# A change to a kernel

A Trainium2 kernel in Tile for eight cores. Each change is traced through the code before it is run; then its result is given, and at the end why.

## The inputs

From the reference program:

~~~python
D_MODEL = 1024
BATCH = 1
SEQ = 256
DEPTH = 2
N_MIXERS = 2
N_CONV_LAYERS = (DEPTH + N_MIXERS - 1) // N_MIXERS
N_ATTN_LAYERS = DEPTH // N_MIXERS
CONV_WIDTH = 3
N_HEADS = 16
N_KV_HEADS = 4
HEAD_DIM = D_MODEL // N_HEADS
GROUP = N_HEADS // N_KV_HEADS
WINDOW = 128
BLOCK = 128
NEG_INF = -1e30
N_BUCKETS = 32
MAX_DISTANCE = 128
PEER_HEADS = 8
N_KEYS = 128
N_EXPERTS = N_KEYS * N_KEYS
PEER_TOPK = 16
QUERY_DIM = 256
SUB_DIM = QUERY_DIM // 2
PEER_CHUNK = 128
RMS_EPS = 1e-6
kernel_name = "hybrid_conv_swa_peer_encoder"
_drawn_inputs = setup_float32
def setup_float32(seed: int = 0) -> dict:
    key = jax.random.key(0)
    ks = jax.random.split(key, 20)
    D = D_MODEL
    nrm = lambda k, shape, scale: jax.random.normal(k, shape, jnp.float32) * scale
    qkv_cols = (N_HEADS + 2 * N_KV_HEADS) * HEAD_DIM
    return {
        "x": nrm(ks[0], (BATCH, SEQ, D), 1.0),
        "conv_norm_g": 1.0 + nrm(ks[1], (N_CONV_LAYERS, D), 0.02),
        "conv_w_in": nrm(ks[2], (N_CONV_LAYERS, D, 3 * D), D ** -0.5),
        "conv_w": nrm(ks[3], (N_CONV_LAYERS, CONV_WIDTH, D), CONV_WIDTH ** -0.5),
        "conv_w_out": nrm(ks[4], (N_CONV_LAYERS, D, D), D ** -0.5),
        "attn_norm_g": 1.0 + nrm(ks[5], (N_ATTN_LAYERS, D), 0.02),
        "attn_w_qkv": nrm(ks[6], (N_ATTN_LAYERS, D, qkv_cols), D ** -0.5),
        "attn_sink": nrm(ks[7], (N_ATTN_LAYERS, N_HEADS), 0.5),
        "attn_w_o": nrm(ks[8], (N_ATTN_LAYERS, N_HEADS * HEAD_DIM, D), (N_HEADS * HEAD_DIM) ** -0.5),
        "rel_bias": nrm(ks[9], (N_BUCKETS, N_HEADS), 0.1),
        "ffn_norm_g": 1.0 + nrm(ks[10], (DEPTH, D), 0.02),
        "peer_w_q": nrm(ks[11], (DEPTH, D, PEER_HEADS * QUERY_DIM), D ** -0.5),
        "peer_subkeys": nrm(ks[12], (DEPTH, PEER_HEADS, 2, N_KEYS, SUB_DIM), SUB_DIM ** -0.5),
        "peer_u": nrm(ks[13], (DEPTH, N_EXPERTS, D), D ** -0.5),
        "peer_v": nrm(ks[14], (DEPTH, N_EXPERTS, D), D ** -0.5),
        "final_norm_g": 1.0 + nrm(ks[15], (D,), 0.02),
    }
def setup_float32(seed=0):
    import zlib
    import numpy as np
    out = dict(_drawn_inputs(seed))
    spreads = {}
    factors = {'attn_norm_g': 8.0,
     'attn_sink': 8.0,
     'rel_bias': 7.997,
     'ffn_norm_g': 8.0,
     'peer_w_q': 3.693,
     'peer_subkeys': 3.701,
     'peer_u': 4.061,
     'peer_v': 3.651,
     'final_norm_g': 2.877}
    for name, (base, spread) in spreads.items():
        noise = np.random.default_rng([zlib.crc32(name.encode()), seed]).standard_normal(out[name].shape)
        drawn = base * np.exp(spread * noise) if base else spread * noise
        out[name] = __import__('jax').numpy.asarray(drawn.astype(out[name].dtype))
    for name, factor in factors.items():
        out[name] = (out[name] * factor).astype(out[name].dtype)
    return out
def setup_inputs():
    return {k: jnp.asarray(v).astype(jnp.bfloat16) for k, v in setup_float32(0).items()}
~~~

## The kernel

This version passes the check below. Parts that the changes do not touch are left out, as marked.

~~~python
import numpy as np
import ml_dtypes
import concourse.bass as bass
from concourse import mybir
from concourse.kernels.custom_comms import mesh
F32 = mybir.dt.float32
F16 = mybir.dt.float16
BF = mybir.dt.bfloat16
U32 = mybir.dt.uint32
I32 = mybir.dt.int32
A = mybir.AluOpType
AF = mybir.ActivationFunctionType
AX = mybir.AxisListType.X
RG = [list(range(8))]
EIGHT = ("core_a", "core_b", "hbm")
EPS = 1e-6
# ... lines 17 to 23 stand in the diff
        "conv_w": (None, None, EIGHT),
        "rel_bias": (None, EIGHT),
        "attn_sink": (None, EIGHT),
        "peer_u": (None, EIGHT, None),
        "peer_v": (None, EIGHT, None),
    }
def bias_onehot():
    t = np.zeros((33, 512), np.float32)
# ... lines 32 to 40 left out
def kernel(tc, ins, outs):
    nc = tc.nc
    V, S, P, T = nc.vector, nc.scalar, nc.gpsimd, nc.tensor
    out = outs[0]
    import contextlib
    stack = contextlib.ExitStack()
    with stack:
        cp = stack.enter_context(tc.sbuf_pool(name="const", bufs=1))
        wp = stack.enter_context(tc.sbuf_pool(name="wts", bufs=1))
        ap_ = stack.enter_context(tc.sbuf_pool(name="act", bufs=1))
        sp = stack.enter_context(tc.sbuf_pool(name="small", bufs=1))
        ps = stack.enter_context(tc.psum_pool(name="psum", bufs=2))
# ... lines 53 to 59 stand in the diff
                tc.add_manual_dep(d.ins, chain[-DEPTH].ins.name, sync_dep, reason="bulk load pacing")
            chain.append(d)
        xnat = ap_.tile([128, 2, 1024], BF, name="xnat", tag="gsnd")
# ... lines 63 to 75 stand in the diff
            )
        xown = ap_.tile([32, 1024], BF, name="xown", tag="xa")
        nc.sync.dma_start(out=xown[:], in_=ins["x"][0, bass.ds(pid * 32, 32), :])
        io_i = cp.tile([128, 128], I32, name="io_i")
        P.iota(io_i[:], pattern=[[1, 128]], base=0, channel_multiplier=0)
        io_p = cp.tile([128, 1], I32, name="io_p")
        P.iota(io_p[:], pattern=[[0, 1]], base=0, channel_multiplier=1)
        io_f = cp.tile([128, 128], F32, name="io_f")
        V.tensor_copy(io_f[:], io_i[:])
        io_pf = cp.tile([128, 1], F32, name="io_pf")
        V.tensor_copy(io_pf[:], io_p[:])
        idf = cp.tile([128, 128], F32, name="idf")
        V.tensor_scalar(idf[:], io_f[:], io_pf[:, 0:1], None, A.is_equal)
        io_r = cp.tile([128, 1], F32, name="io_r")
        V.tensor_scalar(io_r[:], io_pf[:], -1.0, 127.0, A.mult, A.add)
        idr = cp.tile([128, 128], BF, name="idr")
        V.tensor_scalar(idr[:], io_f[:], io_r[:, 0:1], None, A.is_equal)
        idb = cp.tile([128, 128], BF, name="idb")
        V.tensor_copy(idb[:], idf[:])
# ... lines 95 to 101 stand in the diff
        P.tensor_copy(iorep[:], io_f[:, :].unsqueeze(2).to_broadcast([128, 128, 8]))
        gall = cp.tile([128, 48], F32, name="gall")
        gps = ps.tile([128, 1024], BF, name="gps", tag="tr")
# ... lines 105 to 134 stand in the diff
            V.tensor_copy(rsb[:], rsA[:, a : a + 1].to_broadcast([128, 128]))
            T.matmul(rb_ps[:, a * 128 : a * 128 + 128], rsb[:], idf[:], start=True, stop=True)
        phA = ap_.tile([128, 1794], F32, name="phA", tag="grcv")
        RB, cv, gb, yv, RB2, zc = (phA[:, 256 * j : 256 * j + 256] for j in range(6))
        zp = phA[:, 1536:1794]
        V.tensor_copy(RB, rb_ps[:, 0:256])
        xh = ap_.tile([128, 2, 8, 256], F16, name="xh", tag="ah")
        for half in range(2):
            tp = ps.tile([128, 4, 256], BF, name="tp", tag="tr")
            for kk in range(4):
                k = half * 4 + kk
                for a in range(2):
                    T.transpose(tp[:, kk, a * 128 : a * 128 + 128], xnat[:, a, k * 128 : k * 128 + 128], idb[:])
            for kk in range(4):
                k = half * 4 + kk
                S.activation(xh[:, 0, k, :], tp[:, kk, :], AF.Copy, scale=g_conv[:, k : k + 1])
                V.scalar_tensor_tensor(xh[:, 1, k, :], tp[:, kk, :], g_conv[:, k : k + 1], xh[:, 0, k, :], A.mult, A.subtract)
        x0T = ap_.tile([128, 8, 32], F32, name="x0T", tag="xr", bufs=2)
        xo_ps = ps.tile([128, 8, 32], BF, name="xo_ps", tag="tr")
# ... lines 154 to 284 stand in the diff
            for hh in range(2):
                for pp in range(2):
                    for hl in range(npass):
                        for hq in range(4):
                            m = (4 * hh + hq) * 2 + pp
                            T.matmul(
                                sc[32 * hq : 32 * hq + 32, hh, pp, :], qs[:, m, hl, :], skT[:, m, :],
                                start=(hl == 0), stop=(hl == npass - 1), tile_position=(0, 32 * hq),
                            )
            scs = sp.tile([128, 2, 2, 128], F32, name="scs")
            for hh in range(2):
                S.copy(scs[:, hh], sc[:, hh])
            sv = sp.tile([128, 2, 2, 16], F32, name="sv")
            si = sp.tile([128, 2, 2, 16], U32, name="si")
            for hh in range(2):
                for pp in range(2):
                    s_ = scs[:, hh, pp, :]
                    s2 = sp.tile([128, 128], F32, name="s2")
                    V.max(sv[:, hh, pp, 0:8], s_)
                    V.match_replace(s2[:], sv[:, hh, pp, 0:8], s_, NEG)
                    V.max(sv[:, hh, pp, 8:16], s2[:])
                    V.max_index(si[:, hh, pp, 0:8], sv[:, hh, pp, 0:8], s_)
                    V.max_index(si[:, hh, pp, 8:16], sv[:, hh, pp, 8:16], s2[:])
            sir = sp.tile([128, 2, 16, 2, 16], F16, name="sir")
            for pp in range(2):
                P.tensor_copy(sir[:, pp], si[:, :, pp, :].rearrange("p h a -> p a h").unsqueeze(3).to_broadcast([128, 16, 2, 16]))
            tv = sp.tile([128, 2, 16], F32, name="tv")
            po = sp.tile([128, 2, 16], U32, name="pos")
            for hh in range(2):
                cand = sp.tile([128, 16, 16], F32, name="cand", tag="sq")
                V.tensor_tensor(
                    cand[:], sv[:, hh, 0, :].unsqueeze(2).to_broadcast([128, 16, 16]),
                    sv[:, hh, 1, :].unsqueeze(1).to_broadcast([128, 16, 16]), A.add,
                )
                cf = cand[:].rearrange("p a b -> p (a b)")
                c2 = sp.tile([128, 256], F32, name="c2", tag="xn")
                V.max(tv[:, hh, 0:8], cf)
                V.match_replace(c2[:], tv[:, hh, 0:8], cf, NEG)
                V.max(tv[:, hh, 8:16], c2[:])
                V.max_index(po[:, hh, 0:8], tv[:, hh, 0:8], cf)
                V.max_index(po[:, hh, 8:16], tv[:, hh, 8:16], c2[:])
            sel = sp.tile([128, 3, 32], F16, name="sel")
# ... lines 327 to 333 stand in the diff
            V.tensor_scalar(pa[:, 1, :], pv, 15, None, A.bitwise_and)
            paf = sp.tile([128, 2, 32], F16, name="paf")
            V.tensor_copy(paf[:], pa[:])
            eq = sp.tile([128, 2, 16, 32], F16, name="eq")
            for pp in range(2):
                V.tensor_tensor(eq[:, pp], paf[:, pp, :].unsqueeze(1).to_broadcast([128, 16, 32]), io16[:], A.is_equal)
            V.tensor_tensor(eq[:], eq[:], sir[:].rearrange("p q a h k -> p q a (h k)"), A.mult)
            for w in (8, 4, 2):
                V.tensor_tensor(eq[:, :, 0:w], eq[:, :, 0:w], eq[:, :, w : 2 * w], A.add)
            V.tensor_tensor(sel[:, 0:2, :], eq[:, :, 0], eq[:, :, 1], A.add)
            zs = sp.tile([128, 2], F32, name="zs")
            V.tensor_reduce(zs[:], ee[:], AX, A.add)
            rz = sp.tile([128, 2], F32, name="rz")
            V.reciprocal(rz[:], zs[:])
            V.tensor_tensor(sel[:, 2, :].rearrange("p (h k) -> p h k", h=2), ee[:], rz[:].unsqueeze(2).to_broadcast([128, 2, 16]), A.mult)
            selh = sp.tile([128, 3, 32], F16, name="selh")
            V.transpose(selh[:].rearrange("p a b -> p (a b)"), sel[:].rearrange("p a b -> p (a b)"))
            oh = ap_.tile([128, 2, 2, 128, 8], F16, name="oh", tag="ah")
            gsnd = ap_.tile([128, 2, 128, 16], F16, name="gsnd", tag="gsnd")
            grcv = ap_.tile([128, 2, 8, 256], F16, name="grcv", tag="grcv")
            for c in range(4):
                t0, t1 = c * 8, c * 8 + 8
                bc = lambda q: selh[:, q, t0:t1].unsqueeze(1).to_broadcast([128, 128, 8])
                ohi, ohj = oh[:, c % 2, 0], oh[:, c % 2, 1]
                V.tensor_tensor(ohi, iorep[:], bc(0), A.is_equal)
# ... lines 359 to 365 stand in the diff
                    tb0 = (t0 + 4 * c2_) % 16
                    S.copy(gsnd[:, c // 2, :, tb0 : tb0 + 4], gps_[:].rearrange("p t i -> p i t"))
                if c % 2 == 1:
                    hf = c // 2
# ... lines 370 to 426 stand in the diff
        nc.sync.dma_start(out=w_a[:, :, 0:128], in_=wqkv[:, bass.ds(pid * 128, 128)].rearrange("(k p) c -> p k c", p=128))
        for dup in range(2):
            nc.sync.dma_start(
                out=w_a[:, :, 128 + 64 * dup : 192 + 64 * dup],
                in_=wqkv[:, bass.ds(hb * 64 + 1024, 64)].rearrange("(k p) c -> p k c", p=128),
            )
        nc.sync.dma_start(out=w_a[:, :, 256:320], in_=wqkv[:, bass.ds(hb * 64 + 1280, 64)].rearrange("(k p) c -> p k c", p=128))
        rbx = cp.tile([33, 2], BF, name="rbx")
        V.memset(rbx[:], 1.0)
        nc.sync.dma_start(out=rbx[0:32, :], in_=ins["rel_bias"][:, :])
        ohb = sp.tile([33, 512], BF, name="ohb", tag="scs")
        nc.sync.dma_start(out=ohb[:], in_=nc.inline_tensor(bias_onehot(), name="bias_onehot")[:, :])
        snk = cp.tile([128, 2], BF, name="snk")
        nc.sync.dma_start(out=snk[:], in_=ins["attn_sink"][:, :].to_broadcast([128, 2]))
        snf = cp.tile([128, 2, 2], F32, name="snf")
        V.tensor_copy(snf[:], snk[:].unsqueeze(2).to_broadcast([128, 2, 2]))
        tb_ps = ps.tile([2, 512], F32, name="tb_ps", tag="mm")
        T.matmul(tb_ps[:], rbx[:], ohb[:], start=True, stop=True)
        tb = sp.tile([2, 512], BF, name="tb", tag="eq")
        V.tensor_copy(tb[:], tb_ps[:])
        tbd = dp.tile([2, 512], BF, name="tbd")
        nc.sync.dma_start(out=tbd[:, :], in_=tb[:])
        bt = cp.tile([128, 2, 2, 256], BF, name="bt")
        for q in range(2):
            base = tbd[:, :]
            src = bass.AP(base.tensor, base.offset + 128 - 128 * q, [[1, 128], [512, 2], [1, 256]])
            nc.sync.dma_start(out=bt[:, :, q, :], in_=src)
# ... lines 454 to 532 stand in the diff
~~~

## The check

Each version is built for the chip and then run in the instruction-level simulator with its race detector on. The run must end, and the outputs must be finite and agree with the reference within bounds. A version can fail by a data race, a semaphore race, a deadlock, NaN or inf, wrong values, a read of memory that it has not written, or a refusal by the build. The simulator fills memory that was never written with NaN and refuses most reads of bytes that still belong to an earlier tile. Tile gives a tile its slot at its first write; tiles of one tag take their slots in the order in which the code first writes them, while other ready work may be reordered; a deadlock over slots is found when the kernel is built.

## Change 1, to the kernel above

~~~diff
--- before.py
+++ after.py
@@ -17,7 +17,6 @@
 NEG = -3.0e38
 DEPTH = 4
 GROUPS_P = ((0, 4), (4, 8))
-GROUPS_V = ((0, 4), (4, 6), (6, 8))
 BUCKET_STARTS = [0, 1, 2, 3, 4, 5, 6, 7, 8, 12, 16, 23, 32, 46, 64, 91]
 def input_shard_spec():
     return {
@@ -53,7 +52,12 @@
         dp = stack.enter_context(tc.tile_pool(name="dram", bufs=1, space=bass.MemoryType.DRAM))
         pid = nc.sync.partition_id()
         sync_dep = mybir.DependencyInfo(mybir.DependencyClass.Sync, mybir.DependencyReason.DATA)
+        order_dep = mybir.DependencyInfo(mybir.DependencyClass.NoSync, mybir.DependencyReason.SCHED_ONLY)
         chain = []
+        def order(inst, prev):
+            if prev is not None:
+                tc.add_manual_dep(inst.ins, prev.ins.name, order_dep, reason="stream order")
+            return inst
         def bulk(dst, src):
             d = nc.sync.dma_start(out=dst, in_=src)
             if len(chain) >= DEPTH:
@@ -63,13 +67,13 @@
         for a in range(2):
             nc.sync.dma_start(out=xnat[:, a, :], in_=ins["x"][0, 128 * a : 128 * a + 128, :])
         grow = cp.tile([48, 128], BF, name="grow")
-        nc.gpsimd.dma_start(out=grow[0:8, :], in_=ins["conv_norm_g"][0, :].rearrange("(a p) -> a p", p=128))
-        nc.gpsimd.dma_start(out=grow[8:24, :], in_=ins["ffn_norm_g"][:, :].rearrange("l (a p) -> (l a) p", p=128))
-        nc.gpsimd.dma_start(out=grow[24:32, :], in_=ins["attn_norm_g"][0, :].rearrange("(a p) -> a p", p=128))
-        nc.gpsimd.dma_start(out=grow[32:40, :], in_=ins["final_norm_g"][:].rearrange("(a p) -> a p", p=128))
-        nc.gpsimd.dma_start(out=grow[40:43, :], in_=ins["conv_w"][0, :, :])
+        nc.scalar.dma_start(out=grow[0:8, :], in_=ins["conv_norm_g"][0, :].rearrange("(a p) -> a p", p=128))
+        nc.scalar.dma_start(out=grow[8:24, :], in_=ins["ffn_norm_g"][:, :].rearrange("l (a p) -> (l a) p", p=128))
+        nc.scalar.dma_start(out=grow[24:32, :], in_=ins["attn_norm_g"][0, :].rearrange("(a p) -> a p", p=128))
+        nc.scalar.dma_start(out=grow[32:40, :], in_=ins["final_norm_g"][:].rearrange("(a p) -> a p", p=128))
+        nc.scalar.dma_start(out=grow[40:43, :], in_=ins["conv_w"][0, :, :])
         w_in = wp.tile([128, 8, 3, 128], BF, name="w_in", tag="w_a")
-        for g in (0, 1, 2):
+        for g in (1, 2, 0):
             nc.sync.dma_start(
                 out=w_in[:, :, g, :],
                 in_=ins["conv_w_in"][0, :, bass.ds(pid * 128 + g * 1024, 128)].rearrange("(k p) c -> p k c", p=128),
@@ -95,7 +99,11 @@
         idh = cp.tile([128, 128], F16, name="idh")
         V.tensor_copy(idh[:], idf[:])
         ones = cp.tile([128, 128], F32, name="ones")
-        V.memset(ones[:], 1.0)
+        V.memset(ones[:], 1.0 / 1024)
+        mhalf = cp.tile([128, 32], F32, name="mhalf")
+        V.memset(mhalf[:], -0.5)
+        euler = cp.tile([128, 32], F32, name="euler")
+        V.memset(euler[:], 2.718281828459045)
         iorep = cp.tile([128, 128, 8], F16, name="iorep")
         io16 = cp.tile([128, 16, 32], F16, name="io16")
         P.tensor_copy(io16[:], io_f[:, 0:16].unsqueeze(2).to_broadcast([128, 16, 32]))
@@ -105,30 +113,18 @@
         T.transpose(gps[:, 0:43], grow[0:43, :], idb[0:43, 0:43])
         V.tensor_copy(gall[:, 0:43], gps[:, 0:43])
         g_conv, g_ffn, g_attn, g_fin, cw = gall[:, 0:8], (gall[:, 8:16], gall[:, 16:24]), gall[:, 24:32], gall[:, 32:40], gall[:, 40:43]
-        def newton(dst, m, n, name):
-            ii = sp.tile([128, n], I32, name="nw_i", tag=f"nwi{n}")
-            V.tensor_scalar(ii[:].bitcast(U32), m.bitcast(U32), 1, None, A.logical_shift_right)
-            y = sp.tile([128, n], I32, name="nw_y", tag=f"nwy{n}")
-            V.tensor_scalar(y[:], ii[:], -1.0, float(0x5F1FFFF9), A.mult, A.add)
-            yf = y[:].bitcast(F32)
-            t = sp.tile([128, n], F32, name="nw_t", tag=f"nwt{n}")
-            y1 = sp.tile([128, n], F32, name="nw_y1", tag=f"nwy1{n}")
-            c = -0.703952253
-            V.tensor_tensor(t[:], yf, yf, A.mult)
-            V.tensor_tensor(t[:], t[:], m, A.mult)
-            V.scalar_tensor_tensor(y1[:], t[:], 2.38924456, yf, A.subtract, A.mult)
-            V.tensor_tensor(t[:], y1[:], y1[:], A.mult)
-            V.tensor_tensor(t[:], t[:], m, A.mult)
-            V.tensor_scalar(t[:], t[:], -0.5 * c * c * c, 1.5 * c, A.mult, A.add)
-            V.tensor_tensor(dst, t[:], y1[:], A.mult)
+        def rsqrt(dst, m, n):
+            t = sp.tile([128, n], F32, name="rs_t", tag=f"rst{n}")
+            V.tensor_scalar(t[:], m, EPS, None, A.add)
+            P.tensor_tensor(dst, t[:], mhalf[:, 0:n], A.pow)
         ss = cp.tile([128, 2], F32, name="ss")
         junk = sp.tile([128, 1024], BF, name="junk", tag="eq")
         for a in range(2):
             S.activation(junk[:], xnat[:, a, :], AF.Square, accum_out=ss[:, a : a + 1])
         msA = cp.tile([128, 2], F32, name="msA")
-        V.tensor_scalar(msA[:], ss[:], 1.0 / 1024, EPS, A.mult, A.add)
+        V.tensor_scalar(msA[:], ss[:], 1.0 / 1024, None, A.mult)
         rsA = cp.tile([128, 2], F32, name="rsA")
-        newton(rsA[:], msA[:], 2, "A")
+        rsqrt(rsA[:], msA[:], 2)
         rb_ps = ps.tile([128, 512], F32, name="rb_ps", tag="mm")
         for a in range(2):
             rsb = sp.tile([128, 128], F32, name="rsb")
@@ -154,131 +150,158 @@
         for k in range(8):
             T.transpose(xo_ps[:, k, :], xown[:, k * 128 : k * 128 + 128], idb[0:32, 0:32])
         V.tensor_copy(x0T[:], xo_ps[:])
+        V.memset(zp[:, 0:1], 0.0)
+        V.memset(zp[:, 257:258], 0.0)
+        V.tensor_tensor(RB2, RB, RB, A.mult)
         gp = {}
-        for g in (0, 1, 2):
+        pe_last = None
+        for g in (1, 2, 0):
             gp[g] = ps.tile([128, 256], F32, name=f"gp{g}", tag="acc", bufs=4)
             for k in range(8):
                 for hl in range(2):
-                    T.matmul(gp[g][:], w_in[:, k, g, :], xh[:, hl, k, :], start=(k == 0 and hl == 0), stop=(k == 7 and hl == 1))
-        V.memset(zp[:, 0:1], 0.0)
-        V.memset(zp[:, 257:258], 0.0)
-        V.tensor_tensor(RB2, RB, RB, A.mult)
-        V.tensor_tensor(gb, gp[0][:], RB, A.mult)
-        V.tensor_tensor(zc, gp[1][:], RB2, A.mult)
-        V.tensor_tensor(zp[:, 1:257], gp[2][:], zc, A.mult)
-        V.tensor_scalar(cv, zp[:, 1:257], cw[:, 1:2], None, A.mult)
-        V.scalar_tensor_tensor(cv, zp[:, 0:256], cw[:, 0:1], cv, A.mult, A.add)
-        V.scalar_tensor_tensor(cv, zp[:, 2:258], cw[:, 2:3], cv, A.mult, A.add)
-        V.tensor_tensor(yv, gb, cv, A.mult)
-        def split_a2a(src, name):
-            snd = ap_.tile([128, 8, 2, 32], F16, name="sp_snd")
+                    pe_last = T.matmul(gp[g][:], w_in[:, k, g, :], xh[:, hl, k, :], start=(k == 0 and hl == 0), stop=(k == 7 and hl == 1))
+            if g == 1:
+                V.tensor_tensor(zc, gp[1][:], RB2, A.mult)
+            elif g == 2:
+                V.tensor_tensor(zp[:, 1:257], gp[2][:], zc, A.mult)
+                V.tensor_scalar(cv, zp[:, 1:257], cw[:, 1:2], None, A.mult)
+                V.scalar_tensor_tensor(cv, zp[:, 0:256], cw[:, 0:1], cv, A.mult, A.add)
+                V.scalar_tensor_tensor(cv, zp[:, 2:258], cw[:, 2:3], cv, A.mult, A.add)
+                V.tensor_tensor(gb, cv, RB, A.mult)
+            else:
+                V.tensor_tensor(yv, gp[0][:], gb, A.mult)
+        def a2a_tok(snd):
             rcv = ap_.tile([128, 8, 64], F16, name="sp_rcv")
-            sv = src.rearrange("p (s t) -> p s t", t=32)
-            V.tensor_copy(snd[:, :, 0, :], sv)
-            V.tensor_tensor(snd[:, :, 1, :], sv, snd[:, :, 0, :], A.subtract)
             mesh.tile_mesh_alltoall_device(tc, rcv[:], snd[:].rearrange("p s h t -> p s (h t)"), replica_groups=RG)
             return rcv
-        def proj_out(rcv, w, resid, name):
+        def proj_out(rcv, w, resid, name, prev):
             xt = ap_.tile([128, 8, 32], F32, name=name, tag="xr", bufs=2)
             for g0, g1 in GROUPS_P:
                 po = ps.tile([128, 4, 64], F32, name="po", tag="mm")
                 for db in range(g0, g1):
                     for r in range(8):
-                        T.matmul(po[:, db - g0, :], w[:, r, db * 128 : db * 128 + 128], rcv[:, r, :], start=(r == 0), stop=(r == 7))
+                        m = T.matmul(po[:, db - g0, :], w[:, r, db * 128 : db * 128 + 128], rcv[:, r, :], start=(r == 0), stop=(r == 7))
+                        if g0 == 0 and db == 0 and r == 0:
+                            order(m, prev)
                 n = g1 - g0
                 V.tensor_tensor(xt[:, g0:g1, :], po[:, 0:n, 0:32], resid[:, g0:g1, :], A.add)
                 V.tensor_tensor(xt[:, g0:g1, :], po[:, 0:n, 32:64], xt[:, g0:g1, :], A.add)
-            return xt
-        def rms(xt, gamma, groups):
-            sm_ps = ps.tile([128, 32], F32, name="sm_ps", tag="mm")
-            xg = sp.tile([128, 8, 32], F32, name="xg")
-            sq = sp.tile([128, 8, 32], F32, name="sq")
-            red = sp.tile([128, 3, 32], F32, name="red")
-            for j, (g0, g1) in enumerate(groups):
-                V.tensor_tensor(sq[:, g0:g1], xt[:, g0:g1], xt[:, g0:g1], A.mult)
-                V.tensor_reduce(red[:, j, :], sq[:, g0:g1].rearrange("p k t -> p t k"), AX, A.add)
-                T.matmul(sm_ps[:], ones[:], red[:, j, :], start=(j == 0), stop=(j == len(groups) - 1))
-                V.tensor_tensor(xg[:, g0:g1], xt[:, g0:g1], gamma[:, g0:g1].unsqueeze(2).to_broadcast([128, g1 - g0, 32]), A.mult)
-            ms = sp.tile([128, 32], F32, name="ms")
-            V.tensor_scalar(ms[:], sm_ps[:], 1.0 / 1024, EPS, A.mult, A.add)
-            rstd = sp.tile([128, 32], F32, name="rstd")
-            newton(rstd[:], ms[:], 32, "r")
-            return xg, rstd[:].unsqueeze(1).to_broadcast([128, 8, 32])
-        def norm_split(xt, gamma, npass, groups):
-            xg, rb = rms(xt, gamma, groups)
-            xs = ap_.tile([128, npass, 8, 32], F16, name=f"xs{npass}")
-            V.tensor_tensor(xs[:, 0], xg[:], rb, A.mult)
-            if npass == 2:
-                xn = sp.tile([128, 8, 32], F32, name="xn")
-                V.tensor_tensor(xn[:], xg[:], rb, A.mult)
-                V.tensor_tensor(xs[:, 1], xn[:], xs[:, 0], A.subtract)
-            return xs
-        def gather_x(xs, npass):
-            xa = ap_.tile([128, 8, npass, 8, 32], F16, name="xa", tag="xa")
+            return xt, m
+        class Norm:
+            def __init__(self, xt, gamma, t0, w):
+                self.xt, self.gamma, self.t0, self.w = xt, gamma, t0, w
+                self.sm = ps.tile([128, 32], F32, name="sm_ps", tag="mm")
+                self.xg = sp.tile([128, 8, w], F32, name="xg", tag="xg")
+                self.sq = sp.tile([128, 8, w], F32, name="sq", tag="sq")
+                self.red = sp.tile([128, 2, w], F32, name="red", tag="red")
+                self.rstd = sp.tile([128, w], F32, name="rstd", tag="rstd")
+            def feed(self, j, g0, g1, prev=None):
+                x = self.xt[:, g0:g1, self.t0 : self.t0 + self.w]
+                w = self.w
+                V.tensor_tensor(self.sq[:, g0:g1], x, x, A.mult)
+                V.tensor_reduce(self.red[:, j, :], self.sq[:, g0:g1].rearrange("p k t -> p t k"), AX, A.add)
+                m = order(T.matmul(self.sm[:, 0:w], ones[:], self.red[:, j, :], start=(j == 0), stop=(j == 1)), prev)
+                V.tensor_tensor(self.xg[:, g0:g1], x, self.gamma[:, g0:g1].unsqueeze(2).to_broadcast([128, g1 - g0, w]), A.mult)
+                if j == 1:
+                    rsqrt(self.rstd[:], self.sm[:, 0:w], w)
+                return m
+            def rb(self):
+                return self.rstd[:].unsqueeze(1).to_broadcast([128, 8, self.w])
+        def split_x(nm, xs, npass):
+            h0, nh = nm.t0 // 16, nm.w // 16
+            vw = lambda a: a.rearrange("p k (h t) -> p h k t", t=16)
+            rb = nm.rstd[:].rearrange("p (h t) -> p h t", t=16).unsqueeze(2).to_broadcast([128, nh, 8, 16])
+            xg = vw(nm.xg[:])
+            for h in range(nh):
+                V.tensor_tensor(xs[:, h0 + h, 0], xg[:, h], rb[:, h], A.mult)
+                if npass == 2:
+                    xn = sp.tile([128, 8, 16], F32, name="xn", tag="xn")
+                    V.tensor_tensor(xn[:], xg[:, h], rb[:, h], A.mult)
+                    V.tensor_tensor(xs[:, h0 + h, 1], xn[:], xs[:, h0 + h, 0], A.subtract)
+        def new_xs(npass):
+            return ap_.tile([128, 2, npass, 8, 16], F16, name=f"xs{npass}")
+        def new_xa(npass):
+            return ap_.tile([128, 2, 8, npass, 8, 16], F16, name="xa", tag="xa")
+        def gather_x(xs, xa, hf):
             mesh.tile_mesh_allgather_device(
-                tc, xa[:].rearrange("p r h k t -> p r (h k t)"), xs[:].rearrange("p h k t -> p (h k t)"), "R p f -> S p R f", replica_groups=RG
+                tc, xa[:, hf].rearrange("p r h k t -> p r (h k t)"), xs[:, hf].rearrange("p h k t -> p (h k t)"), "R p f -> S p R f", replica_groups=RG
             )
-            return xa
-        rcv = split_a2a(yv, "y")
+        snd = ap_.tile([128, 8, 2, 32], F16, name="sp_snd")
+        yvv = yv.rearrange("p (s t) -> p s t", t=32)
+        S.copy(snd[:, :, 0, :], yvv)
+        V.tensor_tensor(snd[:, :, 1, :], yvv, snd[:, :, 0, :], A.subtract)
+        rcv = a2a_tok(snd)
         w_o = wp.tile([128, 8, 1024], BF, name="w_o0", tag="w_o")
         for k in range(0, 8, 2):
             bulk(w_o[:, k : k + 2, :], ins["conv_w_out"][0, k * 128 : k * 128 + 256, :].rearrange("(k p) c -> p k c", p=128))
         def load_sk(l):
-            skT = wp.tile([128, 16, 128], BF, name="skT", tag="skT")
-            bulk(skT[:], ins["peer_subkeys"][l].rearrange("h q n d -> n (h q) d"))
-            return skT
+            skn = wp.tile([128, 2, 8, 128], BF, name="skn", tag="skT")
+            flat = ins["peer_subkeys"][l].rearrange("h q (a b) d -> (h q a) (b d)", b=8)
+            for a in range(2):
+                bulk(skn[:, a].rearrange("p b d -> p (b d)"), flat[a * 128 : a * 128 + 128, :])
+            return skn
         def load_wq(l):
             wq = wp.tile([128, 8, 2048], BF, name="wq", tag="wq")
             for k in range(8):
                 bulk(wq[:, k, :], ins["peer_w_q"][l, k * 128 : k * 128 + 128, :])
             return wq
-        def prep_sk(skT):
-            for half in range(2):
+        def prep_sk(skn):
+            skT = skn[:].rearrange("p a b d -> p (a b) d")
+            for a in range(2):
                 tp = ps.tile([128, 8, 128], BF, name="tps", tag="tr")
-                for j in range(8):
-                    T.transpose(tp[:, j, :], skT[:, half * 8 + j, :], idb[:])
-                S.copy(skT[:, half * 8 : half * 8 + 8, :], tp[:])
+                for b in range(8):
+                    T.transpose(tp[:, b, :], skn[:, a, b, :], idb[:])
+                S.copy(
+                    skT[:, a * 8 : a * 8 + 8, :].rearrange("p m (a b) -> p m a b", b=8),
+                    tp[:].rearrange("p b (m a) -> p m a b", m=8),
+                )
             return skT
         def load_u(l):
-            uT = wp.tile([128, 16, 8, 128], BF, name="uT", tag="uT")
+            uT = [wp.tile([128, 8, 8, 128], BF, name=f"uT{j}", tag=f"uT{j}") for j in range(2)]
             for i in range(16):
-                bulk(uT[:, i].rearrange("p k e -> p (k e)"), ins["peer_u"][l, i * 128 : i * 128 + 128, :])
+                bulk(uT[i // 8][:, i % 8].rearrange("p k e -> p (k e)"), ins["peer_u"][l, i * 128 : i * 128 + 128, :])
             return uT
-        def prep_u(uT):
-            for i in range(16):
+        def prep_u(uT, i0, i1, engines, prev=None):
+            last = prev
+            for i in range(i0, i1):
+                blk = uT[i // 8][:, i % 8]
                 tp = ps.tile([128, 8, 128], BF, name="tpu", tag="tr")
                 for k in range(8):
-                    T.transpose(tp[:, k, :], uT[:, i, k, :], idb[:])
-                if i % 2 == 0:
-                    S.copy(uT[:, i], tp[:])
+                    m = T.transpose(tp[:, k, :], blk[:, k, :], idb[:])
+                    if k == 0:
+                        order(m, last)
+                last = m
+                if engines[i % len(engines)] == "a":
+                    S.copy(blk, tp[:])
                 else:
-                    V.tensor_copy(uT[:, i], tp[:])
+                    V.tensor_copy(blk, tp[:])
+            return last
         def load_v(l):
             vt = wp.tile([128, 16, 1024], BF, name="vt", tag="vt")
             for i in range(16):
                 bulk(vt[:, i, :], ins["peer_v"][l, i * 128 : i * 128 + 128, :])
             return vt
-        def peer(xt, l, wts):
+        def peer(xt, xs, xa, l, wts, ublocks, gamma_next, done):
             skT, wq, uT, vt = wts
             npass = 2 if l == 0 else 1
-            xs = norm_split(xt, g_ffn[l], npass, GROUPS_P)
-            xa = gather_x(xs, npass)
             W = 32 * npass
             qp = [ps.tile([128, 8, W], F32, name=f"qp{b}", tag="mm") for b in range(2)]
             qs = sp.tile([128, 16, npass, 32], F16, name="qs", tag=f"qs{npass}", bufs=1)
+            half = lambda a: a.rearrange("p m (h t) -> p m h t", t=16)
             for b in range(2):
                 for mm in range(8):
                     m = b * 8 + mm
                     for k in range(8):
-                        T.matmul(qp[b][:, mm, :], wq[:, k, m * 128 : m * 128 + 128], xs[:, :, k, :], start=(k == 0), stop=(k == 7))
+                        T.matmul(qp[b][:, mm, :], wq[:, k, m * 128 : m * 128 + 128], xs[:, :, :, k, :], start=(k == 0), stop=(k == 7))
                 qd = qs[:, b * 8 : b * 8 + 8]
                 if npass == 1:
                     S.copy(qd[:, :, 0, :], qp[b][:])
                 else:
+                    qv = qp[b][:].rearrange("p m (h l t) -> p m h l t", h=2, l=2)
                     qlo = sp.tile([128, 8, 32], F32, name="qlo", tag="sq")
-                    S.copy(qlo[:], qp[b][:, :, 32:64])
+                    S.copy(half(qlo[:]), qv[:, :, :, 1, :])
                     qf = sp.tile([128, 8, 32], F32, name="qf", tag="xn")
-                    V.tensor_tensor(qf[:], qp[b][:, :, 0:32], qlo[:], A.add)
+                    V.tensor_tensor(half(qf[:]), qv[:, :, :, 0, :], half(qlo[:]), A.add)
                     S.copy(qd[:, :, 0, :], qf[:])
                     V.tensor_tensor(qd[:, :, 1, :], qf[:], qd[:, :, 0, :], A.subtract)
             sc = ps.tile([128, 2, 2, 128], F32, name="sc", tag="mm")
@@ -327,7 +350,8 @@
             te = sp.tile([128, 2, 16], F32, name="te")
             V.tensor_tensor(te[:], tv[:], tv[:, :, 0:1].to_broadcast([128, 2, 16]), A.subtract)
             ee = sp.tile([128, 2, 16], F32, name="ee")
-            S.activation(ee[:], te[:], AF.Exp)
+            fl = lambda a: a.rearrange("p a b -> p (a b)")
+            P.tensor_tensor(fl(ee[:]), euler[:], fl(te[:]), A.pow)
             pa = sp.tile([128, 2, 32], U32, name="pa")
             pv = po[:].rearrange("p a b -> p (a b)")
             V.tensor_scalar(pa[:, 0, :], pv, 4, None, A.logical_shift_right)
@@ -359,7 +383,7 @@
                 V.tensor_tensor(ohj, iorep[:], bc(1), A.is_equal)
                 V.tensor_tensor(ohi, ohi, bc(2), A.mult)
                 for c2_ in range(2):
-                    gps_ = ps.tile([128, 4, 128], F32, name="gps_", tag="acc", bufs=4)
+                    gps_ = ps.tile([128, 4, 128], F32, name="gps_", tag="mm")
                     for tt in range(4):
                         t = 4 * c2_ + tt
                         T.matmul(gps_[:, tt, :], ohj[:, :, t], ohi[:, :, t], start=True, stop=True)
@@ -370,57 +394,87 @@
                     mesh.tile_mesh_alltoall_device(
                         tc, grcv[:, hf], gsnd[:, hf].rearrange("p (s i) t -> p s (i t)", s=8), replica_groups=RG
                     )
-            gdt = F32 if npass == 2 else F16
-            ge = ap_.tile([128, 16, 256], F32 if npass == 2 else F16, name="ge", tag="ge")
+            ge = ap_.tile([128, 16, 2, 128], F32 if npass == 2 else F16, name="ge", tag="ge")
             for i2 in range(8):
-                hp = ps.tile([128, 2, 256], F32, name="hp", tag="mm")
+                prep_u(uT, max(2 * i2, ublocks), 2 * i2 + 2, "av")
+                hp = ps.tile([128, 2, 256], F32, name="hp", tag="acc", bufs=4)
                 for ii in range(2):
+                    i = 2 * i2 + ii
                     for k in range(8):
                         for hl in range(npass):
                             T.matmul(
-                                hp[:, ii, :], uT[:, 2 * i2 + ii, k, :], xa[:, :, hl, k, :],
+                                hp[:, ii, :], uT[i // 8][:, i % 8, k, :], xa[:, :, :, hl, k, :],
                                 start=(k == 0 and hl == 0), stop=(k == 7 and hl == npass - 1),
                             )
-                S.activation(ge[:, 2 * i2 : 2 * i2 + 2, :], hp[:], AF.Gelu)
-            ah = ap_.tile([128, 16, 256], F16, name="ah", tag="ah")
+                last_gelu = S.activation(ge[:, 2 * i2 : 2 * i2 + 2].rearrange("p i h t -> p i (h t)"), hp[:], AF.Gelu)
+            if l == 0:
+                order(S.activation(warm[:, 1:2], warm[:, 0:1], AF.Exp), last_gelu)
+            ah = ap_.tile([128, 2, 16, 128], F16, name="ah", tag="ah")
+            odt = F32 if npass == 2 else F16
+            osn = ap_.tile([128, 2, 2, 512], odt, name="osn", tag="ge")
+            orc = ap_.tile([128, 2, 2, 8, 64], odt, name="orc", tag="gsnd")
+            xo = ap_.tile([128, 8, 32], F32, name=f"xpeer{l}", tag="xr", bufs=2)
+            osum = sp.tile([128, 4, 16], F32, name="osum", tag="osum")
             for hf in range(2):
                 for i4 in range(4):
                     isl = slice(4 * i4, 4 * i4 + 4)
-                    vw = lambda a: a.rearrange("p i (r h t) -> p h i r t", r=8, h=2)[:, hf]
-                    gev = vw(ge[:, isl, :])
+                    vw = lambda a: a.rearrange("p i (r t) -> p i r t", t=16)
                     gv = grcv[:, hf].rearrange("p r (i t) -> p i r t", t=16)[:, isl]
-                    for ii in range(4):
-                        V.tensor_tensor(vw(ah[:, isl, :])[:, ii], gev[:, ii], gv[:, ii], A.mult)
-            odt = F32 if npass == 2 else F16
-            osn = ap_.tile([128, 2048], odt, name="osn", tag="xa")
-            orc = ap_.tile([128, 2048], odt, name="orc", tag="gsnd")
-            xo = ap_.tile([128, 8, 32], F32, name=f"xpeer{l}", tag="xr", bufs=2)
-            osum = sp.tile([128, 8, 32], F32, name="osum", tag="sq")
-            for g0, g1 in GROUPS_V:
-                vps = [ps.tile([128, 256], F32, name="vp", tag="acc", bufs=4) for _ in range(g0, g1)]
-                for i in range(16):
+                    V.tensor_tensor(vw(ah[:, hf, isl]), vw(ge[:, isl, hf]), gv, A.mult)
+            last = None
+            for hf in range(2):
+                nm = Norm(xo, gamma_next, 16 * hf, 16)
+                for j, (g0, g1) in enumerate(GROUPS_P):
+                    vp = ps.tile([128, 4, 128], F32, name="vp", tag="acc", bufs=4)
                     for db in range(g0, g1):
-                        T.matmul(vps[db - g0][:], vt[:, i, db * 128 : db * 128 + 128], ah[:, i, :], start=(i == 0), stop=(i == 15))
-                n = g1 - g0
-                piece = osn[:, g0 * 256 : g1 * 256].rearrange("p (s k t) -> p s k t", s=8, t=32)
-                rpiece = orc[:, g0 * 256 : g1 * 256].rearrange("p (r f) -> p r f", r=8)
-                for db in range(g0, g1):
-                    src = vps[db - g0][:].rearrange("p (s t) -> p s t", t=32)
-                    if db % 2 == 0:
-                        S.copy(piece[:, :, db - g0, :], src)
-                    else:
-                        V.tensor_copy(piece[:, :, db - g0, :], src)
-                mesh.tile_mesh_alltoall_device(tc, rpiece, piece.rearrange("p s k t -> p s (k t)"), replica_groups=RG)
-                V.tensor_reduce(osum[:, g0:g1].rearrange("p k t -> p (k t)"), rpiece.rearrange("p r f -> p f r"), AX, A.add)
-                V.tensor_tensor(xo[:, g0:g1], osum[:, g0:g1], xt[:, g0:g1], A.add)
-            return xo
+                        for i in range(16):
+                            last = T.matmul(vp[:, db - g0, :], vt[:, i, db * 128 : db * 128 + 128], ah[:, hf, i, :], start=(i == 0), stop=(i == 15))
+                    piece = osn[:, hf, j].rearrange("p (s k t) -> p s k t", s=8, t=16)
+                    rpiece = orc[:, hf, j]
+                    for c in range(2):
+                        dst = piece[:, :, 2 * c : 2 * c + 2, :]
+                        src = vp[:, 2 * c : 2 * c + 2, :].rearrange("p k (s t) -> p s k t", t=16)
+                        if c == 0:
+                            S.copy(dst, src)
+                        else:
+                            V.tensor_copy(dst, src)
+                    mesh.tile_mesh_alltoall_device(tc, rpiece, piece.rearrange("p s k t -> p s (k t)"), replica_groups=RG)
+                    if hf == 1 and j == 1:
+                        last = done(-1, None, last)
+                    V.tensor_reduce(osum[:].rearrange("p k t -> p (k t)"), rpiece.rearrange("p r f -> p f r"), AX, A.add)
+                    tsl = slice(16 * hf, 16 * hf + 16)
+                    V.tensor_tensor(xo[:, g0:g1, tsl], osum[:], xt[:, g0:g1, tsl], A.add)
+                    m = nm.feed(j, g0, g1, last if hf == 1 and j == 1 else None)
+                last = done(hf, nm, m)
+            return xo, last
+        warm = cp.tile([128, 2], F32, name="warm")
+        V.memset(warm[:], 0.0)
         uT = load_u(0)
-        prep_u(uT)
-        skT = prep_sk(load_sk(0))
+        pe_last = prep_u(uT, 0, 4, "av", pe_last)
+        skn = load_sk(0)
         wq = load_wq(0)
         vt = load_v(0)
-        x1 = proj_out(rcv, w_o, x0T, "x1")
-        x2 = peer(x1, 0, (skT, wq, uT, vt))
+        x1, pe_last = proj_out(rcv, w_o, x0T, "x1", pe_last)
+        xs = new_xs(2)
+        xa = new_xa(2)
+        nm = Norm(x1, g_ffn[0], 0, 32)
+        nm.feed(0, 0, 4)
+        pe_last = nm.feed(1, 4, 8)
+        split_x(nm, xs, 2)
+        for hf in range(2):
+            gather_x(xs, xa, hf)
+        pe_last = prep_u(uT, 4, 10, "av", pe_last)
+        skT = prep_sk(skn)
+        xs_a = new_xs(2)
+        xa_a = [None]
+        def after0(hf, nm, last):
+            if hf < 0:
+                return prep_u(uT1, 0, 4, "av", last)
+            if hf == 0:
+                xa_a[0] = new_xa(2)
+            split_x(nm, xs_a, 2)
+            gather_x(xs_a, xa_a[0], hf)
+            return last
         w_a = wp.tile([128, 8, 320], BF, name="w_a", tag="w_a")
         wqkv = ins["attn_w_qkv"][0]
         hb = pid // 2
@@ -454,79 +508,112 @@
         w_o1 = wp.tile([128, 8, 1024], BF, name="w_o1", tag="w_o")
         for k in range(0, 8, 2):
             bulk(w_o1[:, k : k + 2, :], ins["attn_w_o"][0, k * 128 : k * 128 + 256, :].rearrange("(k p) c -> p k c", p=128))
-        skT1 = prep_sk(load_sk(1))
+        skn1 = load_sk(1)
         wq1 = load_wq(1)
         uT1 = load_u(1)
-        prep_u(uT1)
+        x2, pe_last = peer(x1, xs, xa, 0, (skT, wq, uT, vt), 10, g_attn, after0)
         vt1 = load_v(1)
-        xs = norm_split(x2, g_attn, 2, GROUPS_V)
-        xa = gather_x(xs, 2)
-        qT_ps = ps.tile([128, 256], F32, name="qT_ps", tag="mm")
-        kT_ps = ps.tile([128, 256], F32, name="kT_ps", tag="mm")
-        for dst, c0 in ((qT_ps, 0), (kT_ps, 128)):
-            for k in range(8):
-                for hl in range(2):
-                    T.matmul(dst[:], w_a[:, k, c0 : c0 + 128], xa[:, :, hl, k, :], start=(k == 0 and hl == 0), stop=(k == 7 and hl == 1))
+        xa = xa_a[0]
+        pe_last = prep_u(uT1, 4, 7, "a", pe_last)
+        skT1 = prep_sk(skn1)
+        qk_ps = ps.tile([128, 2, 256], F32, name="qk_ps", tag="mm")
+        vT_ps = ps.tile([64, 256], F32, name="vT_ps", tag="mm")
         qT = ap_.tile([128, 256], F32, name="qT")
-        S.copy(qT[:], qT_ps[:])
         kT = ap_.tile([128, 256], F32, name="kT")
-        V.tensor_copy(kT[:], kT_ps[:])
-        vT_ps = ps.tile([64, 256], F32, name="vT_ps", tag="acc", bufs=4)
-        for k in range(8):
-            for hl in range(2):
-                T.matmul(vT_ps[:], w_a[:, k, 256:320], xa[:, :, hl, k, :], start=(k == 0 and hl == 0), stop=(k == 7 and hl == 1))
         vT = ap_.tile([64, 256], F16, name="vT")
-        S.copy(vT[:], vT_ps[:])
-        v_ps = ps.tile([128, 2, 64], F16, name="v_ps", tag="tr")
-        for a in range(2):
-            T.transpose(v_ps[:, a, :], vT[:, a * 128 : a * 128 + 128], idh[0:64, 0:64])
-        vv = ap_.tile([128, 2, 64], F16, name="vv")
-        V.tensor_copy(vv[:], v_ps[:])
+        nat = lambda a, hf: a.rearrange("p (r h t) -> p h r t", h=2, t=16)[:, hf]
+        rt = lambda a: a.rearrange("p (r t) -> p r t", t=16)
+        for hf in range(2):
+            cs = slice(128 * hf, 128 * hf + 128)
+            for dst, c0, c1 in ((qk_ps[:, 0, cs], 0, 128), (qk_ps[:, 1, cs], 128, 256), (vT_ps[:, cs], 256, 320)):
+                for k in range(8):
+                    for hl in range(2):
+                        m = T.matmul(dst, w_a[:, k, c0:c1], xa[:, hf, :, hl, k, :], start=(k == 0 and hl == 0), stop=(k == 7 and hl == 1))
+                        if hf == 1 and c0 == 0 and k == 0 and hl == 0:
+                            order(m, pe_last)
+            S.copy(nat(qT[:], hf), rt(qk_ps[:, 0, cs]))
+            V.tensor_copy(nat(kT[:], hf), rt(qk_ps[:, 1, cs]))
+            V.tensor_copy(nat(vT[:], hf), rt(vT_ps[:, cs]))
         mx = ap_.tile([128, 2, 2], F32, name="mx")
+        nmx = ap_.tile([128, 2, 2], F32, name="nmx")
+        rsum = ap_.tile([128, 2, 2], F32, name="rsum")
+        pe = ap_.tile([128, 2, 2, 256], F16, name="pe", tag="grcv")
         lg = [ps.tile([128, 2, 256], F32, name=f"lg{h}", tag="acc", bufs=4) for h in range(2)]
         for h in range(2):
             for q in range(2):
                 T.matmul(lg[h][:, q, :], qT[64 * h : 64 * h + 64, 128 * q : 128 * q + 128], kT[64 * h : 64 * h + 64, :], start=True, stop=False)
                 T.matmul(lg[h][:, q, :], idr[:], bt[:, h, q, :], start=False, stop=True)
             V.tensor_reduce(mx[:, h, :], lg[h][:], AX, A.max)
-        V.scalar_tensor_tensor(mx[:], mx[:], 0.125, snf[:], A.mult, A.max)
-        nmx = ap_.tile([128, 2, 2], F32, name="nmx")
-        V.tensor_scalar(nmx[:], mx[:], -1.0, None, A.mult)
+            V.scalar_tensor_tensor(mx[:, h], mx[:, h], 0.125, snf[:, h], A.mult, A.max)
+            V.tensor_scalar(nmx[:, h], mx[:, h], -1.0, None, A.mult)
+            for q in range(2):
+                last_exp = S.activation(pe[:, h, q, :], lg[h][:, q, :], AF.Exp, bias=nmx[:, h, q : q + 1], scale=0.125, accum_out=rsum[:, h, q : q + 1])
+        v_ps = ps.tile([128, 2, 64], F16, name="v_ps", tag="tr")
+        for a in range(2):
+            T.transpose(v_ps[:, a, :], vT[:, a * 128 : a * 128 + 128], idh[0:64, 0:64])
+        vv = ap_.tile([128, 2, 64], F16, name="vv")
+        V.tensor_copy(vv[:], v_ps[:])
         es = ap_.tile([128, 2, 2], F32, name="es")
         V.tensor_tensor(es[:], snf[:], mx[:], A.subtract)
-        S.activation(es[:], es[:], AF.Exp)
-        rsum = ap_.tile([128, 2, 2], F32, name="rsum")
-        pe = ap_.tile([128, 2, 2, 256], F32, name="pe", tag="gsnd")
-        pn = ap_.tile([128, 2, 2, 256], F16, name="pn", tag="grcv")
-        for h in range(2):
-            for q in range(2):
-                S.activation(pe[:, h, q, :], lg[h][:, q, :], AF.Exp, bias=nmx[:, h, q : q + 1], scale=0.125, accum_out=rsum[:, h, q : q + 1])
+        last_exp = order(S.activation(es[:], es[:], AF.Exp), last_exp)
+        order(S.activation(warm[:, 1:2], warm[:, 0:1], AF.Gelu), last_exp)
         V.tensor_tensor(rsum[:], rsum[:], es[:], A.add)
         V.reciprocal(rsum[:], rsum[:])
-        oT_ps = ps.tile([128, 256], F32, name="oT_ps", tag="mm")
+        o_ps = ps.tile([128, 2, 2, 64], F32, name="o_ps", tag="mm")
         for h in range(2):
             pT_ps = ps.tile([128, 2, 256], F16, name="pT_ps", tag="tr")
             for q in range(2):
-                V.tensor_scalar(pn[:, h, q, :], pe[:, h, q, :], rsum[:, h, q : q + 1], None, A.mult)
                 for kt in range(2):
-                    T.transpose(pT_ps[:, kt, 128 * q : 128 * q + 128], pn[:, h, q, 128 * kt : 128 * kt + 128], idh[:])
-            pT = sp.tile([128, 2, 256], F16, name="pT", tag="xg")
-            V.tensor_copy(pT[:], pT_ps[:])
-            for kt in range(2):
-                T.matmul(oT_ps[64 * h : 64 * h + 64, :], vv[:, kt, :], pT[:, kt, :], start=(kt == 0), stop=(kt == 1), tile_position=(0, 64 * h))
-        oT = ap_.tile([128, 256], F32, name="oT")
-        S.copy(oT[:], oT_ps[:])
-        rcv = split_a2a(oT[:], "o")
-        x3 = proj_out(rcv, w_o1, x2, "x3")
-        x4 = peer(x3, 1, (skT1, wq1, uT1, vt1))
-        xg, rb = rms(x4, g_fin, GROUPS_V)
+                    T.transpose(pT_ps[:, kt, 128 * q : 128 * q + 128], pe[:, h, q, 128 * kt : 128 * kt + 128], idh[:])
+            pT = sp.tile([128, 2, 256], F16, name="pT", tag=("xg", "sq")[h])
+            if h == 0:
+                S.copy(pT[:], pT_ps[:])
+            else:
+                V.tensor_copy(pT[:], pT_ps[:])
+            for q in range(2):
+                for kt in range(2):
+                    T.matmul(o_ps[:, q, h, :], pT[:, kt, 128 * q : 128 * q + 128], vv[:, kt, :], start=(kt == 0), stop=(kt == 1))
+        on = sp.tile([128, 2, 2, 64], F32, name="on", tag="xn")
+        V.tensor_tensor(on[:], o_ps[:], rsum[:].rearrange("p h q -> p q h").unsqueeze(3).to_broadcast([128, 2, 2, 64]), A.mult)
+        os_ = sp.tile([128, 2, 2, 128], F16, name="os_", tag="eq")
+        onf = on[:].rearrange("p q h d -> p q (h d)")
+        S.copy(os_[:, 0], onf)
+        V.tensor_tensor(os_[:, 1], onf, os_[:, 0], A.subtract)
+        oT_ps = ps.tile([128, 2, 256], F16, name="oT_ps", tag="tr")
+        for hl in range(2):
+            for q in range(2):
+                pe_last = T.transpose(oT_ps[:, hl, 128 * q : 128 * q + 128], os_[:, hl, q, :], idh[:])
+        snd = ap_.tile([128, 8, 2, 32], F16, name="sp_snd")
+        V.tensor_copy(snd[:], oT_ps[:].rearrange("p l (s t) -> p s l t", t=32))
+        rcv = a2a_tok(snd)
+        pe_last = prep_u(uT1, 7, 11, "av", pe_last)
+        x3, pe_last = proj_out(rcv, w_o1, x2, "x3", pe_last)
+        xs1 = new_xs(1)
+        xa1 = new_xa(1)
+        nm = Norm(x3, g_ffn[1], 0, 32)
+        nm.feed(0, 0, 4)
+        pe_last = nm.feed(1, 4, 8)
+        split_x(nm, xs1, 1)
+        for hf in range(2):
+            gather_x(xs1, xa1, hf)
+        prep_u(uT1, 11, 13, "a", pe_last)
         yb = ap_.tile([128, 8, 32], BF, name="yb")
-        V.tensor_tensor(yb[:], xg[:], rb, A.mult)
-        yo_ps = ps.tile([32, 1024], BF, name="yo_ps", tag="tr")
-        for k in range(8):
-            T.transpose(yo_ps[:, k * 128 : k * 128 + 128], yb[:, k, :], idb[:])
-        yo = ap_.tile([32, 1024], BF, name="yo")
-        V.tensor_copy(yo[:], yo_ps[:])
-        ya = ap_.tile([32, 8, 1024], BF, name="ya", tag="ge")
-        mesh.tile_mesh_allgather_device(tc, ya[:], yo[:], "R p f -> S p R f", replica_groups=RG)
-        nc.sync.dma_start(out=out[0, :, :].rearrange("(r t) d -> t r d", t=32), in_=ya[:])
+        yo_t = []
+        def after1(hf, nm, last):
+            if hf < 0:
+                return last
+            tsl = slice(16 * hf, 16 * hf + 16)
+            V.tensor_tensor(yb[:, :, tsl], nm.xg[:], nm.rb(), A.mult)
+            yo_ps = ps.tile([16, 1024], BF, name="yo_ps", tag="tr")
+            for k in range(8):
+                T.transpose(yo_ps[:, k * 128 : k * 128 + 128], yb[:, k, tsl], idb[:])
+            if hf == 0:
+                yo_t.append(ap_.tile([16, 2, 1024], BF, name="yo", tag="grcv"))
+            yo = yo_t[0][:, hf]
+            S.copy(yo[:, 0:512], yo_ps[:, 0:512])
+            V.tensor_copy(yo[:, 512:1024], yo_ps[:, 512:1024])
+            ya = wp.tile([16, 8, 1024], BF, name=f"ya{hf}", tag=f"uT{hf}")
+            mesh.tile_mesh_allgather_device(tc, ya[:], yo, "R p f -> S p R f", replica_groups=RG)
+            nc.sync.dma_start(out=out[0, :, :].rearrange("(r h t) d -> h t r d", h=2, t=16)[hf], in_=ya[:])
+            return last
+        peer(x3, xs1, xa1, 1, (skT1, wq1, uT1, vt1), 13, g_fin, after1)
~~~

### Trace

1. The hunks in the diff's order.
   - `GROUPS_V` goes; `order()` with a NoSync dependency appears.
   - `grow` loads move from gpsimd to scalar; `w_in` loads run (1, 2, 0).
   - `ones` becomes 1/1024; `mhalf` and `euler` (F32 [128,32]) appear.
   - `newton` becomes `rsqrt`, an add on Vector and a `pow` on Pool.
   - The convolution is regrouped over banks of tag "acc".
   - `Norm`, `split_x` and `gather_x` work in token halves. `skn` is loaded in natural row order, and `uT` is two tiles.
   - `peer` changes: softmax by `pow`, `gps_` on "mm", `hp` on "acc", `osn` on "ge", `orc` on "gsnd", four alltoalls and a `done` callback.
   - The layer-1 loads of `skn1`, `wq1` and `uT1` are traced before `peer(…, 0, …)`; attention and output are rewritten.

2. PSUM space. The pool has `bufs=2`, and "acc" asks for 4. Tags are "tr" 2, "mm" 2 and "acc" 4, so 8 banks. `vp` [128,4,128] F32 is 2048 bytes, `gps_` 2048, `hp` 2048, `qk_ps` 2048 and `tpu` [128,8,128] BF 2048. Each fits one bank and the total is unchanged.

3. Can the early `load_wq(1)` overwrite `wq` before layer 0 reads it? Both tiles use tag "wq" with one slot. `wq1` gets its slot at its first write, and the release of `wq` follows all its accessors, including the `qp` matmuls traced later. The DMA therefore waits for them.

4. Does that waiting form a cycle through `chain`? The order after `vt` is `w_o1` (4), `skn1` (2), `wq1` (8), `uT1` (16), then `vt1`. `w_o1` needs `proj_out` of x1; `skn1` needs the `sc` matmuls; `wq1` needs `qp`; `uT1` needs the `hp` matmuls. Of the bulk loads, layer 0 needs only `w_o`, `uT`, `skn`, `wq` and `vt`, all earlier in the chain. `done(-1)` calls `prep_u(uT1, 0, 4, …)`, after all `hp` reads and before the last `feed`. Nothing before that point needs `uT1`, and `vt1` is loaded after the call. No cycle appears.

5. Single-slot SBUF tags. "ge": `osn` is first written after all eight `ah` products, the last reads of `ge`. "gsnd": `orc` is 2·2·8·64·4 = 8192 bytes, equal to `gsnd`, which the alltoalls have consumed before `grcv` is used. "xa": `xown`, `xa`, `xa_a`, `xa1` follow one another; `xa_a` is first written by the hf=0 gather, after every `hp` matmul. "xg", "sq", "xn": the second `Norm` writes after `split_x` of the first, and `pT` and `on` after that. "xr" with two slots: x0T, x1, x2, x3 and x4 each find their predecessor-but-one dead. `ya{hf}` is 8·1024·2 = 16384 bytes, the size of one `uT` half, and follows the last `hp` read. These close.

6. Coverage of `prep_u`. Layer 0: 0–4, 4–10, then `max(2*i2, 10)` gives 10–16. Layer 1: 0–4, 4–7, 7–11, 11–13, then i2=6 gives `max(12,13)`=13 to 14, and i2=7 gives 14–16. Every block is transposed exactly once.

7. Subkeys. `flat` has 8·2·16 = 256 rows of 8·128. Partition of `skn[:, a]` is m·16+a', and slot b is the key's low part. After the transpose, `tp[d, b, m·16+a']` is copied through `p m a b` to key a'·8+b of row a·8+m. That is the right key. The copy overwrites `skn[:, a]`, whose eight transposes finish first by the tile's write-after-read dependency.

8. Token layout. `xs` is [h, pass, k, t16], so `qp` columns run (h, l, t) and `qv` splits them so. `xa` is [h, r, pass, k, t], so `hp` columns run (h, r, t) and fill `ge[:, i, h, 128]`. `grcv[:, hf]` read as `p i r t` multiplies `ge[:, isl, hf]` in (r, t) order. `vp` columns are (s, t); `piece` is (s, k, t), 8·4·16 = 512. `rpiece` is 8×64, reduced over r into `osum` [4,16] and added at `tsl`. For i4=0, 1 and 3, `isl` is 0:4, 4:8 and 12:16. Indices agree.

9. Is the mean still right? `ones` = 1/1024 makes `sm` the mean square, and `rsqrt` adds EPS. `msA` has `1.0 / 1024` and no EPS, added again once in `rsqrt`. `pow` with −0.5 takes a positive base. For softmax `te` ≤ 0, so euler^te lies in [0,1]. Pool operands are `t`, `mhalf`, `euler`, `te`, all SBUF; the PSUM tile `sm` is read only by Vector. The Trainium skill's PSUM page forbids Pool any PSUM operand, and none is given. It does not say whether Pool takes `pow`.

10. Convolution: before, (gp0·RB)·cv; now gb = cv·RB, then gp0·gb. `RB2` and the borders of `zp` are written before g=1. All remain separate slices of `phA`.

11. Accumulation. The PSUM page says a start clears the written-bits of the whole bank over the output's quadrants. Could two open groups share a bank? `qk_ps` carries four groups, and only the first hf=1 matmul has `order`. If the group at c0=128 ran between steps of c0=0, sums would be lost. Each group is traced whole, k 0–7 and hl 0–1, and same-bank TensorE writes of one tensor keep queue order. `vp` (16 steps per db) and `o_ps` (2 steps per q, h) are likewise sequential. `sm` has one group, and its bank holds nothing else.

12. Attention. `nat` maps (r, t) at half hf to natural tokens. `mx` includes the sink, so `pe` ≤ 1 in F16. `pT[:, kt, 128q…]` against `vv[:, kt]` puts queries on partitions, where `rsum[:, h, q]` lives. `oT_ps` turns back to channels, and `snd` becomes (s, l, t). The score operands and bias are unchanged.

13. Vector operand rules. `qf`, `on`, `xt`, `zc`, `zp` and `yv` each take one PSUM input and one SBUF input. The `gv` product has three free dimensions (4, 8, 16), and the scalar-operand page names three 3-D patterns for this form; with the partition carried separately, as the SBUF page describes, it fits. `selh`, `sir` and `eq` are untouched.

14. Output. `yo_ps` [16,1024] per half, gathered to `ya` (t, r, d), goes to `(r h t) d -> h t r d`[hf]: row r·32+hf·16+t, matching `tsl`. `yo` on "grcv" is first written after both `ah` halves. `warm` is set by memset before any activation reads it, and its second column is never read.

15. Weighing. The riskiest new access is the layer-1 load into `uT`, `wq` and `skT` slots traced ahead of layer 0's use; first-write slot assignment and the release over all accessors close it. What remains uncertain is the acceptance of `pow` on Pool and the collective helper's own code, which the printed lines do not show. No fault follows from the printed code, so the version is expected to pass.

Verdict before the run: it passes the check (chance of passing: 77 in 100).

### Result

The version passed the check.

## Why change 1 passed

A near version was refused by the build:

~~~text
ValueError: Not enough space for pool "small" with 17.65625 kb per partition, max_allocated=0 in MemoryType.SB. There was 12.21875 kb per partition left
Pool allocated at kernel.py:58
~~~

From that version to this one:

~~~diff
--- before.py
+++ after.py
@@ -236,5 +236,5 @@
             bulk(w_o[:, k : k + 2, :], ins["conv_w_out"][0, k * 128 : k * 128 + 256, :].rearrange("(k p) c -> p k c", p=128))
         def load_sk(l):
-            skn = wp.tile([128, 2, 8, 128], BF, name="skn", tag="skn")
+            skn = wp.tile([128, 2, 8, 128], BF, name="skn", tag="skT")
             flat = ins["peer_subkeys"][l].rearrange("h q (a b) d -> (h q a) (b d)", b=8)
             for a in range(2):
@@ -247,5 +247,5 @@
             return wq
         def prep_sk(skn):
-            skT = wp.tile([128, 16, 128], BF, name="skT", tag="skT")
+            skT = skn[:].rearrange("p a b d -> p (a b) d")
             for a in range(2):
                 tp = ps.tile([128, 8, 128], BF, name="tps", tag="tr")
@@ -566,5 +566,5 @@
                 for kt in range(2):
                     T.transpose(pT_ps[:, kt, 128 * q : 128 * q + 128], pe[:, h, q, 128 * kt : 128 * kt + 128], idh[:])
-            pT = sp.tile([128, 2, 256], F16, name="pT", tag=f"pT{h}")
+            pT = sp.tile([128, 2, 256], F16, name="pT", tag=("xg", "sq")[h])
             if h == 0:
                 S.copy(pT[:], pT_ps[:])
@@ -599,4 +599,5 @@
         prep_u(uT1, 11, 13, "a", pe_last)
         yb = ap_.tile([128, 8, 32], BF, name="yb")
+        yo_t = []
         def after1(hf, nm, last):
             if hf < 0:
@@ -607,9 +608,11 @@
             for k in range(8):
                 T.transpose(yo_ps[:, k * 128 : k * 128 + 128], yb[:, k, tsl], idb[:])
-            yo = ap_.tile([16, 1024], BF, name=f"yo{hf}")
+            if hf == 0:
+                yo_t.append(ap_.tile([16, 2, 1024], BF, name="yo", tag="grcv"))
+            yo = yo_t[0][:, hf]
             S.copy(yo[:, 0:512], yo_ps[:, 0:512])
             V.tensor_copy(yo[:, 512:1024], yo_ps[:, 512:1024])
             ya = wp.tile([16, 8, 1024], BF, name=f"ya{hf}", tag=f"uT{hf}")
-            mesh.tile_mesh_allgather_device(tc, ya[:], yo[:], "R p f -> S p R f", replica_groups=RG)
+            mesh.tile_mesh_allgather_device(tc, ya[:], yo, "R p f -> S p R f", replica_groups=RG)
             nc.sync.dma_start(out=out[0, :, :].rearrange("(r h t) d -> h t r d", h=2, t=16)[hf], in_=ya[:])
             return last
~~~

The place most likely to break is SBUF space, together with the slot sharing that buys it. The near version was refused: pool "small" wanted 17.65625 KiB and 12.21875 KiB was left, a shortfall of 5.4375 KiB. The rule comes from the message: the pools together must fit each partition.

The differing lines remove 10 KiB. `tag="skT"` with the in-place `skT = skn[:].rearrange(...)` drops a second tile of 16·128·2 = 4096 bytes. `tag=("xg", "sq")[h]` drops two `pT` tiles of 1024 from "small". `yo` on "grcv" drops two tiles of 2048. By these sizes "small" needs 15.65625 and has 20.21875 KiB.

The sharing is sound. "xg" and "sq" already hold 1024 bytes and their `Norm` readers come earlier. "grcv" holds 8192 bytes against 4096, and `yo` is written only after both `ah` halves have read `grcv`. In `prep_sk` the eight transposes of `skn[:, a]` precede the `S.copy` over the same bytes, and Tile orders that write after those reads. The pass confirms these in the simulator; a chip was not run.

The trace in hindsight. The forecast was right. Steps 5, 7 and 14 decided it: they close the reuse of "xg" and "sq", the in-place `skT`, and `yo` on "grcv", the very lines that separate this version from the refused one. The gap is in SBUF: step 2 totals only the eight PSUM banks, and no step adds the bytes of `small`, `act` and `wts`, though that was the live risk. The pass settles, for the simulator, step 9's open doubt about `pow` on Pool and the collective calls that step 15 left to unprinted helper code.

To carry over. When a change adds or renames tiles in a kernel close to its SBUF limit, add each pool's bytes by tag, then check for every shared tag that the last reader of the tile whose slot is taken does not itself wait, directly or through other work such as the load chain, for the new tile's first write.
